# A change to a kernel

A Trainium2 kernel in raw Bass. Each change is traced through the code before it is run; then its result is given, and at the end why.

## The inputs

From the reference program:

~~~python
D_MODEL = 1024
BATCH = 1
SEQ = 512
DEPTH = 1
DEC_BATCH = 8
DEC_SEQ = 4
PAST_LEN = 4096
PAGE_SIZE = 128
EPS = 1e-6
CONV_W = 4
RG_WIDTH = D_MODEL
RG_BLOCKS = 8
RG_BLOCK_W = RG_WIDTH // RG_BLOCKS
RG_C = 8.0
SSD_INNER = 2 * D_MODEL
SSD_HEADDIM = 64
SSD_HEADS = SSD_INNER // SSD_HEADDIM
SSD_GROUPS = 4
SSD_STATE = 128
SSD_GN = SSD_GROUPS * SSD_STATE
SSD_CONV_DIM = SSD_INNER + 2 * SSD_GN
SSD_CHUNK = 128
PEER_HEADS = 8
PEER_NKEYS = 128
PEER_EXPERTS = PEER_NKEYS * PEER_NKEYS
PEER_KEY_DIM = 256
PEER_HALF = PEER_KEY_DIM // 2
PEER_TOPK = 16
PEER_BLOCK = 128
IN_SIZES = (RG_WIDTH, RG_WIDTH, SSD_INNER, SSD_CONV_DIM, SSD_HEADS, 2 * D_MODEL)
IN_WIDTH = sum(IN_SIZES)
IN_SPLITS = [int(v) for v in np.cumsum(IN_SIZES)[:-1]]
kernel_name = 'hawk_ssd_peer_hybrid_step'
~~~

The reference program's inputs, by name, type and shape:

~~~text
x_prompt: float32 [1, 512, 1024]
x_sample: float32 [8, 4, 1024]
state_rg_h: float32 [1, 8, 1024]
state_rg_conv: float32 [1, 8, 3, 1024]
state_ssd_h: float32 [1, 8, 32, 64, 128]
state_ssd_conv: float32 [1, 8, 3, 3072]
norm_mix: float32 [1, 1024]
w_in: float32 [1, 1024, 9248]
rg_conv_w: float32 [1, 4, 1024]
rg_conv_b: float32 [1, 1024]
rg_wa: float32 [1, 8, 128, 128]
rg_ba: float32 [1, 1024]
rg_wx: float32 [1, 8, 128, 128]
rg_bx: float32 [1, 1024]
rg_lam: float32 [1, 1024]
w_rg_out: float32 [1, 1024, 1024]
ssd_conv_w: float32 [1, 4, 3072]
ssd_conv_b: float32 [1, 3072]
ssd_dt_bias: float32 [1, 32]
ssd_a_log: float32 [1, 32]
ssd_d: float32 [1, 32]
ssd_norm: float32 [1, 2048]
w_ssd_out: float32 [1, 2048, 1024]
w_out: float32 [1, 1024, 1024]
norm_ffn: float32 [1, 1024]
peer_wq: float32 [1, 1024, 2048]
peer_keys: float32 [1, 8, 2, 128, 128]
peer_u: float32 [1, 16384, 1024]
peer_v: float32 [1, 16384, 1024]
norm_final: float32 [1024]
~~~

## The kernel

This version passes the check below. Parts that the changes do not touch are left out, as marked.

~~~python
from contextlib import ExitStack
import numpy as np
import concourse.bass as bass
from concourse import mybir
F32 = mybir.dt.float32
F32R = mybir.dt.float32r
U32 = mybir.dt.uint32
ALU = mybir.AluOpType
ACT = mybir.ActivationFunctionType
AX_X = mybir.AxisListType.X
P = 128
D_MODEL = 1024
SEQ = 512
DEC_B, DEC_L = 8, 4
DEC = DEC_B * DEC_L
TOK = SEQ + DEC
# ... lines 17 to 21 left out
INNER = 2 * D_MODEL
NH, HD, NG, NST = 32, 64, 4, 128
HPG = NH // NG
XB = INNER // P
CONVB = XB + 2 * NG
RGB = D_MODEL // P
CH = 128
NCH = SEQ // CH
# ... lines 30 to 49 left out
_PARAMS = [("norm_mix", KT), ("norm_ffn", KT), ("ssd_norm", XB), ("ssd_d", XB), ("conv_w", CONVB * CONV_W),
           ("conv_b", CONVB), ("rg_conv_w", RGB * CONV_W), ("rg_conv_b", RGB), ("rg_ba", RGB), ("rg_bx", RGB),
           ("rg_lam", RGB), ("dt_bias", NH), ("a_log", NH)]
# ... lines 53 to 56 left out
_CONSTS = [("ident", P), ("tri", P), ("mneg", P), ("ones", P), ("tri_s", DEC), ("mneg_s", DEC), ("blk_s", DEC),
           ("bcol", DEC_B), ("sel", DEC), ("iota", TOPK)]
# ... lines 59 to 62 left out
class Chain:
    def __init__(self, eng, sem):
        self.eng, self.sem, self.base, self.k, self.it, self.per = eng, sem, 0, 0, None, 0
# ... lines 66 to 69 left out
    def step(self, ins):
        ins.then_inc(self.sem, 1)
        self.k += 1
    def wait(self):
        self.eng.wait_ge(self.sem, self.value())
    def link(self, ins):
        self.step(ins)
        self.wait()
    def enter(self, it, per):
        self.base += self.k
        self.k, self.it, self.per = 0, it, per
    def leave(self, n):
        assert self.k == self.per, f"steps in a pass: {self.k}, not {self.per}"
        self.base += n * self.per
        self.k, self.it = 0, None
def hybrid_layer(nc, a):
    with ExitStack() as ctx:
        def sb(name, shape, dt=F32):
            return ctx.enter_context(nc.sbuf_tensor("s_" + name, shape, dt))
        def sem(name):
            return ctx.enter_context(nc.semaphore(name))
        ps = ctx.enter_context(nc.psum_tensor("ps", [P, 8, 512], F32))
        WORK = 16448
        rounded = {}
        def region(name, n):
            t = sb(name, [P, n])
# ... lines 96 to 98 left out
        R1 = region("r1", 2 * KT * TOK)
        R2 = region("r2", CONVB * TOK)
        R3 = region("r3", (RINGW + 2) * KT * P)
        R4 = region("r4", WORK)
        h0 = sb("h0", [P, 2, INNER])
# ... lines 104 to 110 left out
        def places(region, start, end, **shapes):
            out, at = {}, start
            for name, shape in shapes.items():
                out[name] = view(region, at, *shape)
                at += int(np.prod(shape))
            assert at <= end, (at, end)
            return out
        X = view(R1, 0, KT, TOK)
        HN = view(R1, KT * TOK, KT, TOK)
        wring = view(R3, 0, RINGW, KT, P)
        whi = view(R3, RINGW * KT * P, 2, KT, P)
        XBC = view(R2, 0, CONVB, TOK)
        M = XBC[:, XB:XB + KT, :]
        R = XBC[:, 0:KT, :]
        wax_all = view(R2, KT * TOK, RGB, 2, P)
        keys = view(R2, 2 * KT * TOK - HS * NKEYS, HS, NKEYS)
        X2T = view(R2, 0, TILES, D_MODEL)
        scs = R2[:, XB * TOK:XB * TOK + HS * NKEYS]
        rows = view(R2, XB * TOK + HS * NKEYS, 2, D_MODEL)
        LOW2 = WORK - KT * TOK
        w = places(R4, 0, LOW2, sq=(KT, TOK), cb=(2, CBW), acc=(2, CBW), rs=(TOK,), gate=(2, TOK),
                   yf=(2, TOK), ssq=(TOK,), t=(2, TOK))
        sq, cb, acc, rs, gate, yf, ssq, tt = w.values()
        w = places(R4, LOW2, WORK, sp1=(168,), sp2=(168,), sp3=(168,), sp4=(168,))
        sp1, sp2, sp3, sp4 = w.values()
        x2b = view(R4, WORK - 2 * TOK, 2, TOK)
        y_low = [sq, view(R4, LOW2, KT, TOK)]
        m_low, r_low = y_low
# ... lines 139 to 147 stand in the diff
        h2s, qs = tb, x2b
        w = places(R2, TILES * D_MODEL, 2 * KT * TOK - HS * NKEYS, s=(2, NKEYS), s2=(2, NKEYS), c=(TOPK * TOPK,),
                   c2=(TOPK * TOPK,), eq=(2 * TOPK, TOPK))
        tk_s, tk_s2, tk_c, tk_c2, tk_eq = w.values()
# ... lines 152 to 154 left out
        par, con = sb("par", [P, NPAR]), sb("con", [P, NCON])
        wdt_all = region("wdt", 2 * KT * NH)
        wdt, wdt_hi = view(wdt_all, 0, KT, NH), view(wdt_all, KT * NH, KT, NH)
        wax = sb("wax", [P, 2, 2, P])
        hist = sb("hist", [P, CONVB + RGB, DEC_B, PAD])
        rgh0 = sb("rgh0", [P, RGB, DEC_B])
        hist_p = sb("hist_p", [P, CONVB + RGB, PAD])
# ... lines 162 to 168 stand in the diff
        tk_v, tk_i, tk_if = sb("tk_v", [P, 2, TOPK]), sb("tk_i", [P, 2, TOPK], U32), sb("tk_if", [P, 2, TOPK])
        tk_fv, tk_fi = sb("tk_fv", [P, TOPK]), sb("tk_fi", [P, TOPK], U32)
        tk_ab, tk_abf = sb("tk_ab", [P, 2, TOPK], U32), sb("tk_abf", [P, 2, TOPK])
        tk_sel = sb("tk_sel", [P, 2, TOPK])
        tk_nm, tk_e, tk_sum, tk_r = sb("tk_nm", [P, 1]), sb("tk_e", [P, TOPK]), sb("tk_sum", [P, 1]), sb("tk_r", [P, 1])
        gidx, gw = sb("gidx", [P, 2, TOPK], U32), sb("gw", [P, 2, TOPK])
        act_z, slot_w = sb("act_z", [P, 2, TOPK]), sb("slot_w", [P, 2, TOPK])
        g1, g3, gth = sb("g1", [P, GROUP]), sb("g3", [P, GROUP]), sb("gth", [P, GROUP])
        def pc(name):
            o, n = PCOL[name]
            return par[:, o:o + n]
        def pcol(name, i, k=None):
            if k is None:
                return pc(name).unsqueeze(2)[:, i, :]
            return pc(name).rearrange("p (b k) -> p b k", k=CONV_W)[:, i, k:k + 1]
        def cc(name, n=P):
            o, m = CCOL[name]
            return con[0:n, o:o + m]
# ... lines 187 to 192 stand in the diff
            return ps[:, 2 * p:2 * p + 2, 0:HALF]
        def bc(v, n):
            return v.unsqueeze(2).to_broadcast([v.shape[0], v.shape[1], n])
        def bc1(v, n):
            return v.unsqueeze(1).to_broadcast([v.shape[0], n, v.shape[1]])
# ... lines 198 to 201 left out
        ld_x, ld_c, ld_s, ld_late, ld_rows = sem("ld_x"), sem("ld_consts"), sem("ld_small"), sem("ld_late"), sem("ld_rows")
        w_full = [sem(f"w_full{i}") for i in range(RINGW)]
        w_hi, w_lo, unit_done = sem("w_hi"), sem("w_lo"), sem("unit_done")
        xn_ready, hn_hi = sem("xn_ready"), sem("hn_hi")
        out_free = [sem("out_free0"), sem("out_free1")]
        dve_s, act_s, pool_s = sem("dve_steps"), sem("act_steps"), sem("pool_steps")
# ... lines 208 to 214 stand in the diff
            sem(n) for n in ("ab_mm", "seg_ready", "dec_ready", "wgt_ready", "intra_mm"))
        inter_mm, eas_ready, y_done, s_mm, h_done, xd_ready = (
            sem(n) for n in ("inter_mm", "eas_ready", "y_done", "s_mm", "h_done", "xd_ready"))
        h0_in, h0_out = [sem("h0_in0"), sem("h0_in1")], [sem("h0_out0"), sem("h0_out1")]
        h0_dec, bm_ready, hT_out, gb_read = sem("h0_decayed"), sem("bm_ready"), sem("hT_out"), sem("gb_read")
        yg_ready, yf_ready, y_hi, y_gated, yg_sq, ssq_ready, m_ready = (
            sem(n) for n in ("yg_ready", "yf_ready", "y_hi", "y_gated", "yg_squared", "ssq_ready", "m_ready"))
        wax_ready, ax_mm, rg_ri, rg_at, rg_arg, rg_root, rg_scanned, g_in, g_u, g_th, r_ready = (
            sem(n) for n in ("wax_ready", "ax_mm", "rg_ri", "rg_at", "rg_arg", "rg_root", "rg_scanned", "g_in", "g_u", "g_th", "r_ready"))
        x2_ready, x2t_mm, x2t_ready, ss_ready, ss_root = (
            sem(n) for n in ("x2_ready", "x2t_mm", "x2t_ready", "ss_ready", "ss_root"))
        q_ready, sc_mm, sc_ready, sc_moved, h2t_ready, h2s_moved = (
            sem(n) for n in ("q_ready", "sc_mm", "sc_ready", "sc_moved", "h2t_ready", "h2s_moved"))
        fv_ready, ex_ready, idx_ready = sem("fv_ready"), sem("ex_ready"), sem("idx_ready")
        gath = [sem(f"gath{i}") for i in range(RING)]
        gl_in, gl_th, w_ready, diag_ready, slot_free, flushed = (
            sem(n) for n in ("gl_in", "gl_th", "w_ready", "diag_ready", "slot_free", "flushed"))
        fin_mm, fin_ready, stored = sem("fin_mm"), sem("fin_ready"), sem("stored")
        block = ctx.enter_context(nc.Block())
        @block.sync
        def _(sp):
# ... lines 236 to 247 left out
            with sp.Fori(1, U_WO // RINGW + 1) as i:
# ... lines 249 to 251 left out
            with sp.Fori(U_WO // RINGW + 1, UNITS // RINGW) as i:
                refill(i)
            sp.wait_ge(state_kept, CONVB + RGB)
# ... lines 255 to 259 left out
            for q in range(4):
                sp.dma_start(H2T[32 * q:32 * q + DEC, TILES - 1, :], h2s[0:DEC, :]).then_inc(h2s_moved, 16)
            sp.wait_ge(sc_ready, HS)
            for q in range(4):
                sp.dma_start(SC[32 * q:32 * q + DEC, ITERS - 1, :],
                             scs[0:DEC, 512 * q:512 * (q + 1)]).then_inc(sc_moved, 16)
            for i in range(TILES):
                sp.wait_ge(fin_ready, i + 1)
                if i < NCH:
                    sp.dma_start(a["y_prompt"][i * CH:(i + 1) * CH, :], X2T[:, i, :]).then_inc(stored, 16)
                else:
                    sp.dma_start(a["y_sample"], X2T[0:DEC, i, :]).then_inc(stored, 16)
            sp.wait_ge(stored, 16 * (3 + TILES))
        @block.tensor
        def _(pe):
# ... lines 275 to 284 left out
            def plain_section(u0, o0, n_out, rhs):
# ... lines 286 to 290 left out
                with pe.Fori(1 if o0 == 0 else 0, n_out // RINGW) as i:
# ... lines 292 to 305 left out
            for i in range(TILES):
                n = CH if i < NCH else DEC
                for k in range(KT):
                    for t, (xp, wp) in enumerate(((HN, wdt_hi), (X, wdt_hi), (HN, wdt))):
                        last = pe.matmul(ps[0:n, 6, i * NH:(i + 1) * NH], fr(xp[:, k, i * CH:i * CH + n]),
                                         fr(wp[:, k, :]), start=k == 0 and t == 0, stop=k == KT - 1 and t == 2)
            last.then_inc(dt_mm, 1)
            plain_section(U_XBC, O_XBC, CONVB, hn_parts)
            pe.wait_ge(out_free[0], O_Z // 2)
            pe.wait_ge(out_free[1], O_Z // 2)
            pe.wait_ge(dt_ready, 1)
            pe.wait_ge(root_ready, 1)
            def pair_sums(v, k, at, m, sums):
# ... lines 319 to 327 stand in the diff
                    pe.wait_ge(h_done, c * NG)
# ... lines 329 to 335 stand in the diff
                    if not (first and hb < 2):
                        pe.wait_ge(seg_ready, c * 8 + (hb - 1))
                    for k in range(4):
                        h = 4 * hb + k
                        last = pe.matmul(ps[:, hb % 2, k * CH:(k + 1) * CH], dac[:, h:h + 1].to_broadcast([P, P]),
                                         tri, start=True, stop=True)
                    last.then_inc(ab_mm, 1)
                def transposes(b):
                    if b >= 2:
                        pe.wait_ge(tr_free_x, c * 4 + (b - 1))
                    elif not first and b == 0:
                        pe.wait_ge(tr_free_b, c)
# ... lines 348 to 354 stand in the diff
                        pe.wait_ge(tr_free_x, c * 4 + 4)
                    if not (first and g == 0):
# ... lines 357 to 368 stand in the diff
                    if hb % 2 == 0 and not (first and hb == 0):
                        pe.wait_ge(y_done, c * NG + hb // 2)
                    for k in range(4):
                        h = 4 * hb + k
                        o, pr = (h % 2) * HD, (h % HPG) // 2
                        last = pe.matmul(ps[o:o + HD, 2, pr * CH:(pr + 1) * CH], xdt[:, h * HD:(h + 1) * HD],
                                         wgt[:, hb % 2, k * CH:(k + 1) * CH], start=True, stop=True)
# ... lines 376 to 384 left out
                for g in range(NG):
# ... lines 386 to 391 left out
                    if g == 0:
                        pe.wait_ge(xs2_ready, c + 1)
                        pe.wait_ge(tr_free_b, c + 1)
                        pe.wait_ge(cb_sb, c + 1)
                    else:
                        pe.wait_ge(h_done, c * NG + g)
                    pe.matmul(ps[:, 7, :], bt[:, g * NST:(g + 1) * NST], xs2[:, g * 512:(g + 1) * 512],
# ... lines 399 to 411 stand in the diff
            pe.wait_ge(y_done, NCH * NG)
            pe.wait_ge(eas_ready, NCH * NG)
            pe.wait_ge(tr_free_b, NCH)
            pe.matmul(ps[0:n, 5, 0:NH], tri_s, dac, start=True, stop=True)
            pe.matmul(ps[0:n, 5, NH:2 * NH], blk_s, dac, start=True, stop=True)
# ... lines 417 to 423 stand in the diff
                for k in range(16):
                    h = 16 * hb + k
                    last = pe.matmul(ps[0:n, hb, k * n:(k + 1) * n], dac[:, h:h + 1].to_broadcast([n, n]), tri_s,
                                     start=True, stop=True)
                last.then_inc(ab_mm, 1)
            for b in range(5):
# ... lines 430 to 436 stand in the diff
            for hb in range(2):
                pe.wait_ge(wgt_ready, NCH * 8 + hb + 1)
                for k in range(16):
                    h = 16 * hb + k
                    o = (h % 2) * HD
                    last = pe.matmul(ps[o:o + HD, 2, (h // 2) * n:(h // 2 + 1) * n], xdt[0:n, h * HD:(h + 1) * HD],
                                     wgt[0:n, hb, k * n:(k + 1) * n], start=True, stop=True)
                last.then_inc(intra_mm, 1)
            pe.wait_ge(tr_free_x, (NCH + 1) * 4)
            pe.wait_ge(tr_free_b, NCH + 1)
            pe.wait_ge(cb_sb, NCH + 1)
            pe.wait_ge(ed_ready, NCH + 1)
            pe.wait_ge(small_sb, NCH + 1)
            pe.wait_ge(eas_ready, NCH * NG + 1)
            pe.wait_ge(xs2_ready, NCH + 1)
            inter_out = ps[:, 3, :].rearrange("p (k b l) -> p k b l", b=DEC_B, l=DEC_L)
            pe.wait_ge(seg_ready, NCH * 8 + 2)
            def sequences(i):
                for c in range(RINGW):
                    b, j = i * RINGW + c, c % 2
# ... lines 457 to 463 stand in the diff
                        pe.wait_ge(gb_read, b)
                    unit(i * RINGW + (U_GB + c), c, 0, hn_parts)
                    pe.wait_ge(bm_ready, b + 1)
                    pe.wait_ge(h_done, b + NCH * NG)
                    for g in range(NG):
                        last = pe.matmul(ps[:, 4 + g, :], bm[0:n, j, g * NST:(g + 1) * NST],
                                         xs2[0:n, g * 512:(g + 1) * 512], start=True, stop=True)
                    last.then_inc(s_mm, 1)
            for i in range(DEC_B // RINGW):
                sequences(i)
            pe.wait_ge(h_done, NCH * NG + DEC_B)
            pe.wait_ge(y_done, NCH * NG + 1)
            pe.wait_ge(gb_read, KT)
            plain_section(U_Z, O_Z, XB, hn_parts)
            pe.wait_ge(ssq_ready, XB)
            stats(ssq.unsqueeze(1), 1)
            pe.wait_ge(y_gated, XB)
            with pe.Fori(0, KT // 2) as i:
                for j in range(2):
                    pe.wait_ge(out_free[j], i + O_SO // 2)
                    for kk in range(2):
                        unit(i * RINGW + (U_SO + 2 * j + kk), 2 * j + kk, j,
                             (XBC[:, KT * kk:KT * (kk + 1), :], y_low[kk]), start=kk == 0, stop=kk == 1)
            pe.wait_ge(root_ready, 2)
            def rg_products(i, j, first=False):
# ... lines 489 to 492 left out
                pe.wait_ge(conv_done, i * 2 + (CONVB + j + 1))
# ... lines 494 to 502 left out
            with pe.Fori(1, RGB // 2) as i:
# ... lines 504 to 506 left out
            with pe.Fori(0, KT // 2) as i:
# ... lines 508 to 513 left out
            def turn(b):
# ... lines 515 to 518 left out
                for i in range(NCH):
                    pe.transpose(ps[:, 4 + p, i * CH:(i + 1) * CH], x2b[:, p, i * CH:(i + 1) * CH], ident)
                pe.transpose(ps[0:DEC, 6 + p, 0:P], x2b[:, p, SEQ:TOK], ident).then_inc(x2t_mm, 1)
# ... lines 522 to 532 left out
            def scores(q, p, first=False):
# ... lines 534 to 536 left out
                for i in range(NCH):
                    pe.matmul(ps[:, 4 + p, i * CH:(i + 1) * CH], qs[:, p, i * CH:(i + 1) * CH], keys[:, q, :],
                              start=True, stop=True)
                pe.matmul(ps[0:DEC, 6 + p, 0:NKEYS], qs[:, p, SEQ:TOK], keys[:, q, :],
# ... lines 541 to 554 left out
            with pe.Fori(1, HS // RINGW) as i:
# ... lines 556 to 572 left out
            with pe.Fori(1, ITERS) as it:
                experts(it)
            pe.wait_ge(flushed, ITERS)
            for h in range(2):
                last = pe.matmul(ps[0:DEC, 2 + h, :], cc("sel"), X2T[:, TILES - 1, 512 * h:512 * (h + 1)],
# ... lines 578 to 580 left out
        def _(act):
# ... lines 582 to 600 left out
            act.wait_ge(set_ready, 1)
# ... lines 602 to 607 left out
            act.activation(ea_log[:], pc("a_log"), ACT.Exp).then_inc(sp_exp, 1)
            act.wait_ge(sp_in, 1)
            act.activation(sp2, sp3, ACT.Exp).then_inc(sp_exp, 1)
            def to_conv(n, p, banks, frees, first=False):
                if not first:
                    act.wait_ge(conv_done, n - 1)
                    act.wait_ge(state_kept, n - 1)
                ch.step(act.activation(halves(cb[:, p, PAD:PAD + TOK]), outb(banks), ACT.Copy))
                act.activation(seqs(cb[:, p, :])[:, :, PAD:SEQW],
                               ps[:, 2 * banks + 1, SEQ - HALF:HALF].rearrange("p (b l) -> p b l", l=DEC_L),
                               ACT.Copy).then_inc(out_free[frees], 1)
            def silu_out(n, p):
                act.wait_ge(conv_done, n + 1)
                act.activation(XBC[:, n, :], acc[:, p, 0:TOK], ACT.Silu).then_inc(xbc_ready, 1)
# ... lines 622 to 626 left out
                    silu_out(i * RINGW + (c - 1), (c - 1) % 2)
            for c in range(RINGW):
                xbc_block(0, c)
            with act.Fori(1, CONVB // RINGW) as i:
# ... lines 631 to 638 stand in the diff
                act.activation(cbs, ps[:, 7, :].rearrange("p (g t) -> p g t", t=CH), ACT.Copy).then_inc(cb_sb, 1)
                act.wait_ge(small_sb, c + 1)
                if not first:
                    act.wait_ge(xs2_ready, c)
                    act.wait_ge(h_done, c * NG)
                ch.step(act.activation(cdec[:, 0, :], ps[:, 5, NH:2 * NH], ACT.Exp))
                act.activation(ed[:], el[:], ACT.Exp).then_inc(ed_ready, 1)
                def decays(hb):
                    act.wait_ge(seg_ready, c * 8 + (hb + 1))
                    if not (first and hb < 2):
                        act.wait_ge(wgt_ready, c * 8 + (hb - 1))
                    for k in range(4):
                        last = act.activation(dec[:, hb % 2, k * CH:(k + 1) * CH], seg[:, hb % 2, k * CH:(k + 1) * CH],
                                              ACT.Exp, bias=nac[:, 4 * hb + k:4 * hb + k + 1])
                    last.then_inc(dec_ready, 1)
                decays(0)
                act.wait_ge(tr_mm, c * 5 + 5)
                if not first:
                    act.wait_ge(s_mm, c * NG)
                act.activation(bt, ps[:, 6, :], ACT.Copy).then_inc(tr_free_b, 1)
                for g in range(NG):
                    if g:
                        decays(2 * g)
                    act.wait_ge(inter_mm, c * NG + (g + 1))
                    if not (first and g == 0):
# ... lines 664 to 672 stand in the diff
            act.wait_ge(cb_mm, NCH + 1)
            act.wait_ge(wgt_ready, NCH * 8)
            act.activation(cbs[0:n, 0, 0:NG * n], ps[0:n, 7, 0:NG * n], ACT.Copy).then_inc(cb_sb, 1)
            act.wait_ge(small_sb, NCH + 1)
            act.wait_ge(xs2_ready, NCH)
            ch.step(act.activation(cdec[:], ps[:, 5, 2 * NH:(2 + DEC_B) * NH].rearrange("p (b h) -> p b h", h=NH), ACT.Exp))
            act.activation(ed[0:n, :], el[0:n, :], ACT.Exp).then_inc(ed_ready, 1)
            for hb in range(2):
                act.wait_ge(seg_ready, NCH * 8 + hb + 1)
                act.activation(dec[0:n, hb, :], seg[0:n, hb, :], ACT.Exp).then_inc(dec_ready, 1)
            act.wait_ge(tr_mm, NCH * 5 + 5)
            act.wait_ge(s_mm, NCH * NG)
            act.activation(bt[0:n, :], ps[0:n, 6, :], ACT.Copy).then_inc(tr_free_b, 1)
            act.wait_ge(intra_mm, NCH * 8 + 2)
            act.wait_ge(y_done, NCH * NG)
            act.activation(eas, ps[:, 4, :], ACT.Exp).then_inc(eas_ready, 1)
            for b in range(DEC_B):
# ... lines 690 to 692 left out
                if 1 <= b < DEC_B - 1:
# ... lines 694 to 697 left out
            act.wait_ge(y_done, NCH * NG + 1)
# ... lines 699 to 704 left out
            def gated_parts(i, c):
# ... lines 706 to 709 left out
                act.activation(acc[:, j, 0:TOK], tt[:, j, :], ACT.Square).then_inc(yg_sq, 1)
                act.wait_ge(yf_ready, i * RINGW + (c + 1))
                act.activation(fr(XBC[:, i * RINGW + c, :]), yf[:, j, :], ACT.Copy).then_inc(y_hi, 1)
# ... lines 713 to 716 left out
            with act.Fori(1, XB // RINGW) as i:
# ... lines 718 to 720 left out
            gated_parts(XB // RINGW - 1, RINGW - 1)
            act.wait_ge(stat_ready, 2)
            root(ps[:, 4:6, 0:HALF], halves(rs), 1.0 / INNER, root_ready)
            with act.Fori(0, 2 * KT // RINGW) as i:
# ... lines 725 to 729 left out
            def rg_block(i, j, first=False):
                b = i * 2 + j
                done_and_next(i, U_RG, 2 * j)
                to_conv(b + CONVB, j, 0, 0)
# ... lines 734 to 748 left out
                ch.step(act.activation(rg_a, rg_tr, ACT.Exp, scale=cab, bias=cab))
# ... lines 750 to 754 left out
            act.wait_ge(y_gated, XB)
            rg_block(0, 0, True)
            rg_block(0, 1)
            with act.Fori(1, RGB // 2) as i:
# ... lines 759 to 767 left out
            act.wait_ge(set_ready, 3)
            for b in range(KT):
# ... lines 770 to 776 left out
                act.activation(X2T[0:DEC, NCH, b * P:(b + 1) * P], ps[0:DEC, 6 + p, 0:P], ACT.Copy).then_inc(x2t_ready, 1)
# ... lines 778 to 800 left out
            def keep_scores(q, p):
                act.wait_ge(sc_mm, q + 1)
                for i in range(NCH):
                    ch.step(act.activation(SC[:, i * 4:(i + 1) * 4, :].rearrange("p r (k n) -> p (r k) n", n=NKEYS)[:, q, :],
                                           ps[:, 4 + p, i * NKEYS:(i + 1) * NKEYS], ACT.Copy))
                act.activation(scsv[0:DEC, q, :], ps[0:DEC, 6 + p, 0:NKEYS], ACT.Copy).then_inc(sc_ready, 1)
# ... lines 807 to 814 left out
            with act.Fori(1, last_group) as i:
# ... lines 816 to 823 left out
            def groups(it, j):
                for q in range(TOPK // GROUP):
# ... lines 826 to 829 left out
                    for s in range(GROUP):
# ... lines 831 to 833 left out
                        act.activation(diag[:, sl % 4, :], ident, ACT.Copy,
# ... lines 835 to 839 left out
            with act.Fori(1, ITERS) as it:
# ... lines 841 to 847 left out
        def _(pool):
            ch = Chain(pool, pool_s)
            ch.step(pool.memset(fss[:], 0.0))
            ch.step(pool.memset(cb[:, :, 0:PAD], 0.0))
            pool.memset(epst[:], EPS).then_inc(set_ready, 1)
# ... lines 853 to 863 left out
            def conv_side(n, p, frees, freed, first=False):
# ... lines 865 to 869 left out
                ch.step(pool.tensor_copy(hist_p[:, n, :], cb[:, p, SEQ:PAD + SEQ]))
                pool.tensor_copy(hist[:, n, :, :], seqs(cb[:, p, :])[:, :, DEC_L:SEQW]).then_inc(state_kept, 1)
# ... lines 872 to 875 left out
                xbc_side(0, c)
            with pool.Fori(1, CONVB // RINGW) as i:
                ch.enter(i - 1, RINGW)
                for c in range(RINGW):
# ... lines 880 to 912 stand in the diff
                b, j = i * RINGW + c, c % 2
                if not first:
                    pool.wait_ge(s_mm, b + (NCH * NG - 1))
                pool.tensor_tensor(bm[0:n, j, :], bt[0:n, :], cc("bcol", n).unsqueeze(2)[:, b, :].to_broadcast([n, NG * NST]),
                                   ALU.mult).then_inc(bm_ready, 1)
                pool.wait_ge(inter_mm, b + (NCH * NG + 1))
                hv = h0[:, j, :].rearrange("p (h d) -> p h d", d=HD)
                pool.tensor_tensor(hv, hv, bc(cdec[:, b, :], HD), ALU.mult).then_inc(h0_dec, 1)
                low(i * RINGW + (U_GB + c + 2), (c + 2) % RINGW)
            for i in range(DEC_B // RINGW):
# ... lines 923 to 925 left out
            def y_lows(half, i):
                for c in range(RINGW):
# ... lines 928 to 930 left out
                    pool.tensor_tensor(fr(y_low[half][:, i * RINGW + c, :]), yf[:, c % 2, :], fr(XBC[:, n, :]),
                                       ALU.subtract).then_inc(y_gated, 1)
            for half in range(2):
                with pool.Fori(0, KT // RINGW) as i:
                    y_lows(half, i)
            def lows(u0, u1):
                with pool.Fori(0, (u1 - u0) // RINGW) as i:
# ... lines 938 to 942 left out
            def rg_side(i, j, first=False):
# ... lines 944 to 948 left out
                conv_side(b + CONVB, j, 0, b + (O_RG // 2 + 1))
# ... lines 950 to 952 left out
            with pool.Fori(1, RGB // 2) as i:
                ch.enter(i - 1, 2)
                for j in range(2):
                    rg_side(i, j)
                ch.leave(RGB // 2 - 1)
            lows(U_GA, U_WO)
            pool.wait_ge(unit_done, U_WO)
            pool.memset(X2T[:, NCH, :], 0.0).then_inc(set_ready, 1)
            lows(U_WO, U_WQ)
            normalised_low(1)
            pool.memset(SC[:, ITERS, :], 0.0).then_inc(set_ready, 1)
# ... lines 964 to 978 left out
            for j in range(2):
                pool.wait_ge(h0_out[j], 16 * DEC_B // 2)
            gathers(0, 0)
            gathers(0, 1)
            with pool.Fori(1, ITERS) as it:
# ... lines 984 to 986 left out
        def _(dve):
# ... lines 988 to 995 left out
            ch.step(dve.memset(sp1, 0.0))
# ... lines 997 to 999 left out
            ch.step(dve.tensor_tensor(fr(wdt), wdt, fr(wdt_hi), ALU.subtract))
# ... lines 1001 to 1003 left out
            nt = NCH * NH
            ch.step(dve.tensor_tensor(sp1[:, 0:nt].rearrange("p (t h) -> p t h", h=NH),
                                      ps[:, 6, 0:nt].rearrange("p (t h) -> p t h", h=NH), bc1(pc("dt_bias"), NCH), ALU.add))
            ch.step(dve.tensor_tensor(sp1[0:DEC, nt:nt + NH], ps[0:DEC, 6, nt:nt + NH], pc("dt_bias")[0:DEC, :], ALU.add))
            ch.link(dve.tensor_scalar(sp1[:, nt + NH:168], pc("rg_lam"), -1.0, None, ALU.mult))
# ... lines 1009 to 1012 left out
            ch.step(dve.tensor_scalar(sp1, sp1, 0.0, None, ALU.max))
# ... lines 1014 to 1022 left out
            spt = sp4[:, 0:TILES * NH].rearrange("p (t h) -> p t h", h=NH)
            ch.step(dve.tensor_copy(DT[:], spt))
            ch.step(dve.scalar_tensor_tensor(out=DA[:], in0=spt, scalar=-1.0, in1=bc1(ea_log[:], TILES),
                                             op0=ALU.mult, op1=ALU.mult))
            ch.step(dve.tensor_scalar(ca[:], sp4[:, TILES * NH:168], -4.0, None, ALU.mult))
            ch.step(dve.tensor_scalar(half_b[:, 0:RGB], pc("rg_ba"), 0.5, None, ALU.mult))
            dve.tensor_scalar(half_b[:, RGB:2 * RGB], pc("rg_bx"), 0.5, None, ALU.mult).then_inc(dt_ready, 1)
            def conv(n, p, frees, freed, weights, bias, blk, guard):
# ... lines 1031 to 1039 left out
                dve.tensor_copy(acc[:, p, SEQ:TOK].rearrange("p (b l) -> p b l", l=DEC_L),
                                seqs(acc[:, p, :])[:, :, 0:DEC_L]).then_inc(conv_done, 1)
            conv(0, 0, 0, 1, "conv_w", "conv_b", 0, None)
            conv(1, 1, 1, 1, "conv_w", "conv_b", 1, None)
            with dve.Fori(1, CONVB // 2) as i:
                ch.enter(i - 1, 8)
                for j in range(2):
                    n = i * 2 + j
                    conv(n, j, j, i + 1, "conv_w", "conv_b", n, (xbc_ready, i * 2 + (j - 1)))
                ch.leave(CONVB // 2 - 1)
            def ssd_chunk(c, first):
                dve.wait_ge(small_mm, c + 1)
# ... lines 1052 to 1054 left out
                ch.link(dve.tensor_scalar(nac[:], ps[:, 5, 0:NH], -1.0, None, ALU.mult))
                dve.tensor_tensor(el[:], ps[:, 5, NH:2 * NH], nac[:], ALU.add).then_inc(small_sb, 1)
                def segments(hb):
# ... lines 1058 to 1060 left out
                    dve.tensor_tensor(seg[:, hb % 2, :].rearrange("p (k t) -> p k t", t=CH),
                                      ps[:, hb % 2, :].rearrange("p (k t) -> p k t", t=CH), bc1(cc("mneg"), 4),
                                      ALU.add).then_inc(seg_ready, 1)
                def weights(hb):
                    if hb == 0:
                        dve.wait_ge(cb_sb, c + 1)
# ... lines 1067 to 1069 left out
                    dve.tensor_tensor(wgt[:, hb % 2, :].rearrange("p (k t) -> p k t", t=CH),
                                      dec[:, hb % 2, :].rearrange("p (k t) -> p k t", t=CH), bc1(cbs[:, hb // 2, :], 4),
                                      ALU.mult).then_inc(wgt_ready, 1)
                def scaled_x(b):
                    dve.wait_ge(tr_mm, c * 5 + (b + 1))
                    if b == 0 and not first:
                        dve.wait_ge(intra_mm, c * 8)
# ... lines 1077 to 1083 stand in the diff
                segments(1)
                scaled_x(2)
                scaled_x(3)
                for g in range(NG):
                    weights(2 * g)
                    if g + 1 < NG:
                        segments(2 * g + 2)
                    weights(2 * g + 1)
                    if g + 1 < NG:
                        segments(2 * g + 3)
                    dve.wait_ge(eas_ready, c * NG + (g + 1))
                    dve.wait_ge(intra_mm, c * 8 + (2 * g + 2))
# ... lines 1096 to 1115 stand in the diff
            ch.link(dve.tensor_scalar(nac[0:n, :], ps[0:n, 5, 0:NH], -1.0, None, ALU.mult))
            dve.tensor_tensor(el[0:n, :], ps[0:n, 5, NH:2 * NH], nac[0:n, :], ALU.add).then_inc(small_sb, 1)
            for hb in range(2):
                sv = seg[0:n, hb, :].rearrange("p (k t) -> p k t", t=n)
                dve.wait_ge(ab_mm, NCH * 8 + hb + 1)
                ch.link(dve.tensor_tensor(sv, ps[0:n, hb, :].rearrange("p (k t) -> p k t", t=n), bc1(cc("mneg_s", n), 16),
                                          ALU.add))
                dve.tensor_tensor(sv, sv, bc(nac[0:n, 16 * hb:16 * hb + 16], n), ALU.add).then_inc(seg_ready, 1)
            for b in range(4):
                dve.wait_ge(tr_mm, NCH * 5 + b + 1)
                if b == 0:
                    dve.wait_ge(intra_mm, NCH * 8)
# ... lines 1128 to 1134 stand in the diff
                for k in range(2):
                    g = 2 * hb + k
                    last = dve.tensor_tensor(wgt[0:n, hb, k * 256:(k + 1) * 256].rearrange("p (k t) -> p k t", t=n),
                                             dec[0:n, hb, k * 256:(k + 1) * 256].rearrange("p (k t) -> p k t", t=n),
                                             bc1(cbs[0:n, 0, g * n:(g + 1) * n], 8), ALU.mult)
                    if k == 0:
                        ch.step(last)
# ... lines 1142 to 1147 left out
            with dve.Fori(0, DEC_B // 2) as i:
                for j in range(2):
                    new_state(i * 2 + j, j)
            dve.wait_ge(inter_mm, NCH * NG + DEC_B)
            dve.wait_ge(eas_ready, NCH * NG + 1)
            dve.wait_ge(intra_mm, NCH * 8 + 2)
# ... lines 1154 to 1160 stand in the diff
            ch.link(dve.memset(ssq, 0.0))
            def gated(i, j, first=False):
                b = i * 2 + j
                dve.wait_ge(out_free[j], i + (O_Z // 2 + 1))
# ... lines 1165 to 1167 left out
                dve.tensor_tensor(tt[:, j, :], gate[:, j, :], XBC[:, b, :], ALU.mult).then_inc(yg_ready, 1)
                dve.wait_ge(yg_ready, b + 1)
                dve.tensor_scalar(yf[:, j, :], tt[:, j, :], pcol("ssd_norm", b), None, ALU.mult).then_inc(yf_ready, 1)
            def square_sum(b, j):
                dve.wait_ge(yg_sq, b + 1)
                dve.tensor_tensor(ssq, ssq, acc[:, j, 0:TOK], ALU.add).then_inc(ssq_ready, 1)
# ... lines 1174 to 1177 left out
            with dve.Fori(1, XB // 2) as i:
# ... lines 1179 to 1181 left out
            square_sum(XB - 1, 1)
# ... lines 1183 to 1185 left out
            with dve.Fori(0, KT // 2) as i:
# ... lines 1187 to 1193 left out
            def rg_conv(b, j, guard):
                conv(b + CONVB, j, 0, b + (O_RG // 2 + 1), "rg_conv_w", "rg_conv_b", b, guard)
# ... lines 1196 to 1203 left out
            def rg_states(b, j):
                dve.wait_ge(conv_done, b + (CONVB + 1))
                ch.link(dve.scalar_tensor_tensor(out=tt[:, 1, :], in0=rg_ti, scalar=1.0, in1=acc[:, j, 0:TOK],
# ... lines 1207 to 1209 left out
                a0 = rg_a[:, SEQ:TOK].rearrange("p (b l) -> p b l", l=DEC_L)[:, :, 0]
                b0 = tt[:, 1, SEQ:TOK].rearrange("p (b l) -> p b l", l=DEC_L)[:, :, 0]
                ch.link(dve.tensor_tensor(tt[:, 0, 0:DEC_B], a0, rgh0[:, b, :], ALU.mult))
                ch.link(dve.tensor_tensor(b0, b0, tt[:, 0, 0:DEC_B], ALU.add))
# ... lines 1214 to 1216 left out
                ch.step(dve.tensor_copy(rgho[:, b, 0:1], rg_h[:, SEQ - 1:SEQ]))
                ch.step(dve.tensor_copy(rgho[:, b, 1:1 + DEC_B],
                                        rg_h[:, SEQ:TOK].rearrange("p (b l) -> p b l", l=DEC_L)[:, :, DEC_L - 1]))
# ... lines 1220 to 1232 left out
            with dve.Fori(1, RGB // 2 - 1) as i:
                ch.enter(i - 1, 2 * 16)
                for j in range(2):
                    rg_block(i * 2 + j, j, (ax_mm, i * 2 + j))
                ch.leave(RGB // 2 - 2)
# ... lines 1238 to 1241 left out
            with dve.Fori(0, KT) as b:
                ch.enter(b, 2)
# ... lines 1244 to 1341 left out
            dve.wait_ge(set_ready, 4)
# ... lines 1343 to 1360 left out
            dve.tensor_copy(X2T[0:DEC, NCH, :].rearrange("p (h d) -> p h d", h=2), ps[0:DEC, 2:4, :]).then_inc(flushed, 1)
# ... lines 1362 to 1451 left out
~~~

## The check

Each version is built for the chip and then run in the instruction-level simulator with its race detector on. The run must end, and the outputs must be finite and agree with the reference within bounds. A version can fail by a data race, a semaphore race, a deadlock, NaN or inf, wrong values, a read of memory that it has not written, or a refusal by the build. The simulator fills memory that was never written with NaN and refuses most reads of bytes that still belong to an earlier tile.

## Change 1, to the kernel above

~~~diff
--- before.py
+++ after.py
@@ -139,9 +139,9 @@
         w = places(R4, 0, KT * TOK, tr=(TOK,), ti=(TOK,), a=(TOK,), q=(TOK,), h=(TOK,), g3=(TOK,))
         rg_tr, rg_ti, rg_a, rg_q, rg_h, rg_g3 = w.values()
         rg_g, rg_g2 = gate, yf
-        w = places(R4, 0, WORK, st=(CONVB, CH), xdt=(INNER,), xs2=(INNER,), xd=(XB, CH), hT=(INNER,), bt=(NG * NST,),
+        w = places(R4, 0, WORK, xdt=(INNER,), xs2=(INNER,), xd=(2, XB * CH), hT=(INNER,), bt=(NG * NST,),
                    cbs=(NG, CH), seg=(2, 512), dec=(2, 512), wgt=(2, 512), eas=(512,), yt=(512,))
-        st, xdt, xs2, xd, hT, bt, cbs, seg, dec, wgt, eas, yt = w.values()
+        xdt, xs2, xd, hT, bt, cbs, seg, dec, wgt, eas, yt = w.values()
         bm = seg
         w = places(R4, 0, WORK - 2 * TOK, SC=(ITERS + 1, 512), H2T=(TILES, D_MODEL), tb=(D_MODEL,))
         SC, H2T, tb = w.values()
@@ -162,7 +162,8 @@
         rgho = sb("rgho", [P, RGB, 1 + DEC_B])
         DT, DA = sb("DT", [P, TILES, NH]), sb("DA", [P, TILES, NH])
         half_b, ca, ea_log = sb("half_b", [P, 2 * RGB]), sb("ca", [P, RGB]), sb("ea_log", [P, NH])
-        dtc, nac, el, ed = sb("dtc", [P, 2, NH]), sb("nac", [P, NH]), sb("el", [P, NH]), sb("ed", [P, NH])
+        nac, el, ed = sb("nac", [P, NH]), sb("el", [P, NH]), sb("ed", [P, NH])
+        c_s = sb("c_s", [P, NG, DEC])
         cdec, dam = sb("cdec", [P, DEC_B, NH]), sb("dam", [P, DEC_B, NH])
         epst = sb("epst", [P, 1])
         fss = sb("fss", [P, 2 * TILES])
@@ -187,6 +188,8 @@
         ident, tri, ones = cc("ident"), cc("tri"), cc("ones")
         def first_pass(i):
             return isinstance(i, int) and i == 0
+        def tokens(k, c):
+            return XBC[:, k, c * CH:(c + 1) * CH if c < NCH else TOK]
         def halves(v):
             return v.rearrange("p (h t) -> p h t", h=2)
         def outb(p):
@@ -208,7 +211,7 @@
         sq_ready, stat_ready, root_ready, hn_ready = (sem(n) for n in ("sq_ready", "stat_ready", "root_ready", "hn_ready"))
         dt_mm, sp_in, sp_exp, dt_ready, set_ready = (sem(n) for n in ("dt_mm", "sp_in", "sp_exp", "dt_ready", "set_ready"))
         hist_in, conv_done, state_kept, xbc_ready = (sem(n) for n in ("hist_in", "conv_done", "state_kept", "xbc_ready"))
-        st_ready, small_mm, small_sb, cb_mm, cb_sb = (sem(n) for n in ("st_ready", "small_mm", "small_sb", "cb_mm", "cb_sb"))
+        samp_ready, small_mm, small_sb, cb_mm, cb_sb = (sem(n) for n in ("samp_ready", "small_mm", "small_sb", "cb_mm", "cb_sb"))
         tr_mm, tr_free_x, tr_free_b, ed_ready, xs2_ready = (
             sem(n) for n in ("tr_mm", "tr_free_x", "tr_free_b", "ed_ready", "xs2_ready"))
         ab_mm, seg_ready, dec_ready, wgt_ready, intra_mm = (
@@ -319,9 +322,9 @@
                 for o in range(2):
                     pe.matmul(ps[o * HD:(o + 1) * HD, 4, at:at + m],
                               v[:, 2 * k + o:2 * k + o + 1].to_broadcast([v.shape[0], HD]), sums, start=True, stop=True)
+            pe.wait_ge(xbc_ready, CONVB)
             def ssd_chunk(c, first):
-                dac = dtc[:, 1, :]
-                pe.wait_ge(st_ready, c + 1)
+                dac = DA[:, c, :]
                 if not first:
                     pe.wait_ge(ed_ready, c)
                     pe.wait_ge(small_sb, c)
@@ -329,7 +332,7 @@
                 pe.matmul(ps[:, 5, 0:NH], tri, dac, start=True, stop=True)
                 pe.matmul(ps[:, 5, NH:2 * NH], ones, dac, start=True, stop=True).then_inc(small_mm, 1)
                 for g in range(NG):
-                    last = pe.matmul(ps[:, 7, g * CH:(g + 1) * CH], st[:, XB + g, :], st[:, XB + NG + g, :],
+                    last = pe.matmul(ps[:, 7, g * CH:(g + 1) * CH], tokens(XB + g, c), tokens(XB + NG + g, c),
                                      start=True, stop=True)
                 last.then_inc(cb_mm, 1)
                 def acum_rows(hb):
@@ -348,7 +351,7 @@
                     elif not first:
                         pe.wait_ge(y_done, c * NG)
                     for k in range(4):
-                        last = pe.transpose(ps[:, 6 if b % 2 == 0 else 3, k * CH:(k + 1) * CH], st[:, 4 * b + k, :], ident)
+                        last = pe.transpose(ps[:, 6 if b % 2 == 0 else 3, k * CH:(k + 1) * CH], tokens(4 * b + k, c), ident)
                     last.then_inc(tr_mm, 1)
                 def inter(g):
                     if g == 0:
@@ -357,12 +360,14 @@
                         pe.wait_ge(y_done, c * NG + g)
                         pe.wait_ge(eas_ready, c * NG + g)
                         pe.wait_ge(h_done, c * NG)
+                    else:
+                        pe.wait_ge(set_ready, 2)
                     for k in range(4):
                         pair_sums(dac, 4 * g + k, k * CH, CH, tri)
                     for k in range(4):
                         pr = 4 * g + k
                         last = pe.matmul(ps[:, 3, k * CH:(k + 1) * CH], hT[:, pr * P:(pr + 1) * P],
-                                         st[:, XB + NG + g, :], start=True, stop=True)
+                                         tokens(XB + NG + g, c), start=True, stop=True)
                     last.then_inc(inter_mm, 1)
                 def intra(hb):
                     pe.wait_ge(wgt_ready, c * 8 + (hb + 1))
@@ -399,13 +404,12 @@
                               start=True, stop=True).then_inc(s_mm, 1)
                     if g + 1 < NG:
                         inter(g + 1)
-            ssd_chunk(0, True)
-            with pe.Fori(1, NCH) as c:
-                ssd_chunk(c, False)
+            for c in range(NCH):
+                ssd_chunk(c, c == 0)
             n = DEC
-            dac = dtc[0:n, 1, :]
+            dac = DA[0:n, NCH, :]
             tri_s, blk_s = cc("tri_s", n), cc("blk_s", n)
-            pe.wait_ge(st_ready, NCH + 1)
+            pe.wait_ge(samp_ready, 1)
             pe.wait_ge(ed_ready, NCH)
             pe.wait_ge(h_done, NCH * NG)
             pe.wait_ge(seg_ready, NCH * 8)
@@ -417,7 +421,7 @@
             pe.matmul(ps[:, 5, 2 * NH:(2 + DEC_B) * NH], ones[0:n, :], dam[0:n].rearrange("p b h -> p (b h)"),
                       start=True, stop=True).then_inc(small_mm, 1)
             for g in range(NG):
-                last = pe.matmul(ps[0:n, 7, g * n:(g + 1) * n], st[:, XB + g, 0:n], st[:, XB + NG + g, 0:n],
+                last = pe.matmul(ps[0:n, 7, g * n:(g + 1) * n], tokens(XB + g, NCH), tokens(XB + NG + g, NCH),
                                  start=True, stop=True)
             last.then_inc(cb_mm, 1)
             for hb in range(2):
@@ -430,7 +434,7 @@
                 if b >= 2:
                     pe.wait_ge(tr_free_x, NCH * 4 + b - 1)
                 for k in range(4):
-                    last = pe.transpose(ps[0:n, 6 if b % 2 == 0 else 3, k * P:(k + 1) * P], st[:, 4 * b + k, 0:n], ident)
+                    last = pe.transpose(ps[0:n, 6 if b % 2 == 0 else 3, k * P:(k + 1) * P], tokens(4 * b + k, NCH), ident)
                 last.then_inc(tr_mm, 1)
             for k in range(XB):
                 pair_sums(dac, k, k * n, n, tri_s)
@@ -457,7 +461,7 @@
                     pe.wait_ge(h0_in[j], i * 32 + 16 * (c // 2 + 1))
                     for k in range(XB):
                         last = pe.matmul(inter_out[:, k, b, :], h0[:, j, k * P:(k + 1) * P],
-                                         st[:, XB + NG + k // 4, 0:n].rearrange("p (b l) -> p b l", l=DEC_L)[:, b, :],
+                                         c_s[:, k // 4, :].rearrange("p (b l) -> p b l", l=DEC_L)[:, b, :],
                                          start=True, stop=True)
                     last.then_inc(inter_mm, 1)
                     if not (first_pass(i) and c == 0):
@@ -631,8 +635,8 @@
                 for c in range(RINGW):
                     xbc_block(i, c)
             silu_out(CONVB - 1, 1)
+            act.wait_ge(state_kept, CONVB)
             def ssd_chunk(c, first):
-                act.wait_ge(st_ready, c + 1)
                 act.wait_ge(cb_mm, c + 1)
                 if not first:
                     act.wait_ge(wgt_ready, c * 8)
@@ -664,9 +668,8 @@
                         act.wait_ge(y_done, c * NG + g)
                     act.activation(eas, ps[:, 4, :], ACT.Exp).then_inc(eas_ready, 1)
                     decays(2 * g + 1)
-            ssd_chunk(0, True)
-            with act.Fori(1, NCH) as c:
-                ssd_chunk(c, False)
+            for c in range(NCH):
+                ssd_chunk(c, c == 0)
             act.wait_ge(h_done, NCH * NG)
             act.dma_start(a["prompt_h"], hT).then_inc(hT_out, 16)
             n = DEC
@@ -880,33 +883,29 @@
                     xbc_side(i, c)
                 ch.leave(CONVB // RINGW - 1)
             pool.wait_ge(xbc_ready, CONVB)
+            pool.wait_ge(state_kept, CONVB)
             pool.wait_ge(dt_ready, 1)
             pool.memset(hT, 0.0).then_inc(set_ready, 1)
-            def ssd_chunk(c, n, cols, first, sample=False):
-                if not first:
+            def skips(c, n):
+                if c >= 2:
+                    pool.wait_ge(y_done, (c - 1) * NG)
+                pool.tensor_tensor(xd[:, c % 2, 0:XB * n].rearrange("p (k t) -> p k t", t=n), XBC[:, 0:XB, c * CH:c * CH + n],
+                                   bc(pc("ssd_d"), n), ALU.mult).then_inc(xd_ready, 1)
+            def state_inputs(c, n):
+                if c:
                     pool.wait_ge(s_mm, c * NG)
-                    pool.wait_ge(y_done, c * NG)
-                ch.step(pool.tensor_copy(st[:, :, 0:n], cols))
-                ch.step(pool.tensor_copy(dtc[0:n, 0, :], DT[0:n, c, :]))
-                last = pool.tensor_copy(dtc[0:n, 1, :], DA[0:n, c, :])
-                if sample:
-                    ch.link(last)
-                    last = pool.tensor_tensor(dam[0:n], bc1(dtc[0:n, 1, :], DEC_B), bc(cc("bcol", n), NH), ALU.mult)
-                last.then_inc(st_ready, 1)
-                pool.wait_ge(st_ready, c + 1)
-                pool.tensor_tensor(xd[:, :, 0:n], st[:, 0:XB, 0:n], bc(pc("ssd_d"), n), ALU.mult).then_inc(xd_ready, 1)
                 pool.wait_ge(ed_ready, c + 1)
                 pool.wait_ge(tr_free_x, c * 4 + 4)
                 pool.tensor_tensor(xs2[0:n].rearrange("p (h d) -> p h d", d=HD), xdt[0:n].rearrange("p (h d) -> p h d", d=HD),
                                    bc(ed[0:n, :], HD), ALU.mult).then_inc(xs2_ready, 1)
-            chunked = XBC[:, :, 0:SEQ].rearrange("p k (c t) -> p k c t", t=CH)
-            ssd_chunk(0, CH, chunked[:, :, 0, :], True)
-            with pool.Fori(1, NCH) as c:
-                ch.enter(c - 1, 2)
-                ssd_chunk(c, CH, chunked[:, :, c, :], False)
-                ch.leave(NCH - 1)
             n = DEC
-            ssd_chunk(NCH, n, XBC[:, :, SEQ:TOK], False, True)
+            skips(0, CH)
+            for c in range(NCH):
+                state_inputs(c, CH)
+                skips(c + 1, CH if c + 1 < NCH else n)
+            ch.step(pool.tensor_copy(c_s[:], XBC[:, XB + NG:CONVB, SEQ:TOK]))
+            pool.tensor_tensor(dam[0:n], bc1(DA[0:n, NCH, :], DEC_B), bc(cc("bcol", n), NH), ALU.mult).then_inc(samp_ready, 1)
+            state_inputs(NCH, n)
             pool.wait_ge(tr_free_b, NCH + 1)
             pool.wait_ge(dec_ready, NCH * 8 + 2)
             def sequence(i, c, first=False):
@@ -1077,7 +1076,7 @@
                         dve.wait_ge(xs2_ready, c)
                     dve.tensor_tensor(xdt[:, b * 512:(b + 1) * 512].rearrange("p (h d) -> p h d", d=HD),
                                       ps[:, 6 if b % 2 == 0 else 3, :].rearrange("p (h d) -> p h d", d=HD),
-                                      bc(dtc[:, 0, 8 * b:8 * b + 8], HD), ALU.mult).then_inc(tr_free_x, 1)
+                                      bc(DT[:, c, 8 * b:8 * b + 8], HD), ALU.mult).then_inc(tr_free_x, 1)
                 segments(0)
                 scaled_x(0)
                 scaled_x(1)
@@ -1096,20 +1095,19 @@
                     dve.wait_ge(xd_ready, c + 1)
                     ch.link(dve.tensor_tensor(yt, ps[:, 3, :], eas, ALU.mult))
                     ch.link(dve.tensor_tensor(yt, ps[:, 2, :], yt, ALU.add))
-                    dve.tensor_tensor(XBC[:, 4 * g:4 * g + 4, 0:SEQ].rearrange("p k (c t) -> p k c t", t=CH)[:, :, c, :],
-                                      yt.rearrange("p (k t) -> p k t", t=CH), xd[:, 4 * g:4 * g + 4, :],
+                    dve.tensor_tensor(XBC[:, 4 * g:4 * g + 4, c * CH:(c + 1) * CH],
+                                      yt.rearrange("p (k t) -> p k t", t=CH), xd[:, c % 2, 512 * g:512 * (g + 1)].rearrange("p (k t) -> p k t", t=CH),
                                       ALU.add).then_inc(y_done, 1)
                     dve.wait_ge(s_mm, c * NG + (g + 1))
                     hg = hT[:, g * 512:(g + 1) * 512]
                     ch.link(dve.tensor_tensor(hg.rearrange("p (h d) -> p h d", d=HD), hg.rearrange("p (h d) -> p h d", d=HD),
                                               bc(cdec[:, 0, 8 * g:8 * g + 8], HD), ALU.mult))
                     dve.tensor_tensor(hg, ps[:, 7, :], hg, ALU.add).then_inc(h_done, 1)
-            dve.wait_ge(st_ready, 1)
-            ssd_chunk(0, True)
-            with dve.Fori(1, NCH) as c:
-                ch.enter(c - 1, 13)
-                ssd_chunk(c, False)
-                ch.leave(NCH - 1)
+            dve.wait_ge(state_kept, CONVB)
+            dve.wait_ge(xbc_ready, CONVB)
+            dve.wait_ge(set_ready, 2)
+            for c in range(NCH):
+                ssd_chunk(c, c == 0)
             n = DEC
             dve.wait_ge(small_mm, NCH + 1)
             dve.wait_ge(dec_ready, NCH * 8)
@@ -1128,7 +1126,7 @@
                     dve.wait_ge(xs2_ready, NCH)
                 dve.tensor_tensor(xdt[0:n, b * 512:(b + 1) * 512].rearrange("p (h d) -> p h d", d=HD),
                                   ps[0:n, 6 if b % 2 == 0 else 3, :].rearrange("p (h d) -> p h d", d=HD),
-                                  bc(dtc[0:n, 0, 8 * b:8 * b + 8], HD), ALU.mult).then_inc(tr_free_x, 1)
+                                  bc(DT[0:n, NCH, 8 * b:8 * b + 8], HD), ALU.mult).then_inc(tr_free_x, 1)
             dve.wait_ge(cb_sb, NCH + 1)
             for hb in range(2):
                 dve.wait_ge(dec_ready, NCH * 8 + hb + 1)
@@ -1154,7 +1152,7 @@
             dve.wait_ge(xd_ready, NCH + 1)
             ch.link(dve.tensor_tensor(yt, ps[:, 3, :], eas, ALU.mult))
             ch.link(dve.tensor_tensor(yt, ps[:, 2, :], yt, ALU.add))
-            dve.tensor_tensor(XBC[:, 0:XB, SEQ:TOK], yt.rearrange("p (k t) -> p k t", t=n), xd[:, :, 0:n],
+            dve.tensor_tensor(XBC[:, 0:XB, SEQ:TOK], yt.rearrange("p (k t) -> p k t", t=n), xd[:, NCH % 2, 0:XB * n].rearrange("p (k t) -> p k t", t=n),
                               ALU.add).then_inc(y_done, 1)
             dve.wait_ge(y_done, NCH * NG + 1)
             dve.wait_ge(hT_out, 16)
~~~

### Trace

1. The diff, in order.
- R4 placement: `st` is dropped, `xd` becomes (2, XB*CH), and every later buffer moves.
- `dtc` is dropped and `c_s` [P,4,32] is added.
- New helper `tokens(k, c)` slices XBC.
- `st_ready` becomes `samp_ready`.
- PE: one wait on xbc_ready 24, DA as `dac`, XBC operands instead of `st`, a `set_ready` 2 wait before the first inter, an unrolled loop, and `c_s` in the sequences.
- ACT: a state_kept 24 wait replaces the st_ready waits, and its loop is unrolled.
- Pool: split into `skips` and `state_inputs`, then `c_s`, `dam` and `samp_ready`.
- DVE: DT read directly, a plain XBC slice for y, `xd` by parity, three waits before the chunks, and the loop unrolled.

2. Space. xdt 2048 + xs2 2048 + xd 4096 + hT 2048 + bt 512 + cbs 512 + seg, dec, wgt 3072 + eas 512 + yt 512 = 15360 words, under WORK = 16448. The old sum was 16384. `c_s` adds 512 B per partition and `dtc` gives back 256 B. R4 keeps its size, so the placement assert holds.

3. `tokens`: the slice stop is `(c + 1) * CH if c < NCH else TOK`. c=0 gives 0:128, c=3 gives 384:512, c=4 gives 512:544. Widths are 128 and 32, as the PSUM outputs require.

4. Do PE's XBC reads precede their writers? `pe.wait_ge(xbc_ready, CONVB)` covers all 24 Silu writes. DA is ready by the earlier `pe.wait_ge(dt_ready, 1)`. DVE's own read of DT comes after tr_mm, which PE increments only after dt_ready.

5. hT's first read: `inter(0)` in chunk 0 takes the new `else` and waits set_ready 2. Pool's epst memset makes the first increment and its hT memset the second; the third and fourth come much later. DVE also waits for 2 before touching hT.

6. Can y overwrite x too early? DVE writes XBC blocks 4g..4g+3 of chunk c after `scaled_x(3)`, which waited tr_mm c*5+4, so all four x transposes are done. It also waited `xd_ready` c+1, so `skips(c)` has read x. Blocks 16 to 23 (B and C) are not written here. Chunk c+1 columns are disjoint elements. This closes.

7. The `xd` parity. skips(2) waits y_done 4, so chunk 0's readers of slot 0 are finished. skips(4), with n=32, waits y_done 12, so chunk 2 is finished. skips(1) uses the untouched slot 1. The view `0:XB*n` is 512 words for the sample and matches DVE's read.

8. xs2: state_inputs(c) waits s_mm 4c, which ends the reads of chunk c-1; c=4 waits 16. Does the order deadlock? skips(c+1) needs y_done 4c, from chunk c-1, which needs only xd_ready c, from skips(c-1), already issued. No cycle appears.

9. Sample: `c_s` is copied before the `dam` multiply that increments samp_ready, and PE waits for 1 before the decode matmuls. The Trainium skill says each Pool core finishes its share of one instruction before starting its share of the next, so completion of `dam` covers `c_s`. `c_s` is needed because M = XBC blocks 16 to 23 are reused by the gate units; B's sample columns are read by cb and the transposes, earlier on PE.

10. Removed chunk loops: the `ch.enter`/`ch.leave` pairs go with them, and `k` simply keeps counting, so `Chain` values stay consistent.

11. Early R4 reuse. xd occupies 4096..8192, over cb and acc. Pool waits xbc_ready 24 and state_kept 24 before writing it, so ACT's and DVE's conv accesses are over. DVE and ACT gained the same state_kept wait. This closes too.

12. Late R4 reuse, since hT moved. Old hT began at 3072 + 2048*3 = 9216; new hT is 2048 + 2048 + 4096 = 8192 to 10240. It is read by an asynchronous transfer, `act.dma_start(a["prompt_h"], hT).then_inc(hT_out, 16)`. Which later buffers now cover 8192..9216?
- sq is 8*544 = 4352. cb and acc take 4*CBW, rs 544, gate 1088.
- CBW: the prompt fills PAD+SEQ = 515 columns (hist_p reads 512..514), and `seqs` needs 8 runs of 7, 56 more. CBW is therefore at least 571.
- gate starts at 4352 + 2284 + 544 = 7180 or later. `gate[:, 1]` spans 7724..8268 at the least CBW, so it overlaps hT by 76 words or more. In the old layout gate lay below 9216 and over xd, whose last read y_done covers.

13. Who writes gate[:, 1], and does anything order it after the transfer? DVE's `gated` waits `out_free[j]` and then reads gate. The printed out_free increments come from ACT's PSUM evacuations, so ACT is taken as gate's writer. Its printed gate before that is `act.wait_ge(y_done, NCH * NG + 1)`. DVE makes that y_done increment before its own `dve.wait_ge(hT_out, 16)`. PE's Z section waits h_done, y_done and gb_read, none of which follows hT_out.

14. Could DVE's wait still cover it indirectly? Only if ACT's second z evacuation follows a DVE product. `gated_parts(XB // RINGW - 1, RINGW - 1)` standing alone at the end indicates that the parts of block b-1 follow the evacuation of block b, so gate[:, 1] is written before ACT first waits on DVE. Lines 699 to 704 are left out, and an hT_out wait there cannot be excluded; the old layout gave ACT no need of one. Being issued from ACT does not order it: the Trainium skill says the full completion semaphore is what shows a DMA's data has landed.

15. Other movers: yf and ssq overlap hT, but DVE writes them after its hT_out wait. `y_low[0]` (0..4352) covers xdt, xs2 and the start of xd; Pool writes it from yf, long after their last readers. These close.

16. Weighing: the chunk handshakes hold. The one access left open on the printed lines is ACT's write of gate[:, 1] into words of hT that the prompt_h transfer reads. In time the transfer probably ends well before, so values would be right, but an ordering check needs only the missing edge. The forecast is a data race, tempered by the unseen ACT lines.

Verdict before the run: it fails with a data race (chance of passing: 33 in 100).

### Result

The version passed the check.

## Why change 1 passed

A near version failed with a data race:

~~~text
RaceCondition: Single-core race (core 0)
WRITE(s_r4) without proper synchronization with prior op READ(s_r4) which is Pool instruction #113, but this WRITE is only synchronized with Pool instructions through #112.
Prior Instruction I-6424 :  PL TensorCopy out=[dt.float32@s_hist_p_set:R[Pool_tmp_6429][[96, 128], [1, 3]]] in=[dt.float32@s_r4_set+5467:[[16448, 128], [1, 3]]]  update:S[pool_steps]++1
Current Instruction I-6437 :  PL TensorTensor out=[dt.float32@s_r4_set+4096:[[16448, 128], [1, 2048]]] in=[dt.float32@s_r2_set:[[13056, 128], [544, 16], [1, 128]], dt.float32@s_par_set+32:[[296, 128], [1, 16], [0, 128]]] op=AluOpType.mult  update:S[xd_ready]++1
~~~

From that version to this one:

~~~diff
--- before.py
+++ after.py
@@ -884,4 +884,5 @@
                 ch.leave(CONVB // RINGW - 1)
             pool.wait_ge(xbc_ready, CONVB)
+            pool.wait_ge(state_kept, CONVB)
             pool.wait_ge(dt_ready, 1)
             pool.memset(hT, 0.0).then_inc(set_ready, 1)
~~~

The place most likely to break is Pool's own ordering. Dropping `st` (3072 words) moves the start of `xd` from word 7168 to 4096. `sq` ends at 8*544 = 4352, where `cb` begins. The message puts the `hist_p` read at +5467 = 4352 + 603 + 512, so CBW is 603 and this is `cb[:, 1]`. The first `skips` writes 4096 to 6144, over it.

In the near version Pool waited there only for `xbc_ready` 24 and `dt_ready` 1, which ACT and DVE raise. The checker found this Pool write "only synchronized with Pool instructions through #112", while the `hist_p` copy is #113. The message points to the rule: the checker wants even two Pool instructions on the same words, a read and then a write, ordered by a wait or an explicit drain.

`pool.wait_ge(state_kept, CONVB)` is the only line that differs. Its last increment is on the `hist` copy issued directly after the `hist_p` copy, so count 24 covers both reads. Before the change the old `xd` lay beyond `cb`. The old `xs2` (5120 to 7168) did overlap it, behind `pool.wait_ge(st_ready, c + 1)`, raised by later Pool copies.

On the chip each core finishes its share in order, and both operands start at partition 0, so the near version's harm there is doubtful (not run).

The trace in hindsight. Steps 12 to 14 carried the forecast: a write of `gate[:, 1]` racing the `prompt_h` transfer. The overlap is real, and with CBW 603 it is 204 words (`gate[:, 1]` is 7852 to 8396, hT starts at 8192). But the missing edge was assumed. Step 14 inferred the order of ACT's evacuations from one trailing call and then weighed that as a fault. The run reported no race there; which wait orders the pair is not shown.

Step 11 met the deciding line and gave it the wrong job: "so ACT's and DVE's conv accesses are over". `state_kept` is raised by Pool's `hist` copy, printed in `conv_side`, so the added Pool wait orders Pool against itself. That was readable beforehand.

Step 8's "needs only xd_ready c" is too narrow: PE waits `xs2_ready` before `inter(1)`, so chunk c-1's later y_done increments also need `state_inputs(c-1)`; that is issued before `skips(c+1)` too, so there is still no cycle. Step 12's 571 was only a lower bound; the message implies 603. Step 9's conclusion stands, but `dam` covers 32 partitions and `c_s` 128, so it also needs the Trainium skill's point (GPSIMD Engine Reference) that completion takes a signal from all eight cores.

To carry over. When a change moves a scratch buffer onto words that the same Pool queue read earlier, look for a Pool wait on a semaphore raised by that read or by a later Pool compute instruction, or by another engine that had itself waited for one of these, or for an explicit Pool drain; the checker does not take Pool issue order as enough.
